# A change to a kernel

A Trainium2 kernel in Tile. Each change is traced through the code before it is run; then its result is given, and at the end why.

## The inputs

From the reference program:

~~~python
D_MODEL = 1024
BATCH = 1
SEQ = 1024
DEPTH = 1
CHUNK = 64
D_MIX = D_MODEL
D_MLSTM = D_MIX // 2
D_POOL = D_MIX - D_MLSTM
N_MLSTM_HEADS = 4
HEAD_DIM = D_MLSTM // N_MLSTM_HEADS
POOL_WINDOWS = (2, 4, 8, 16)
N_POOL_GROUPS = len(POOL_WINDOWS)
POOL_GROUP_DIM = D_POOL // N_POOL_GROUPS
CONV_WIDTH = 4
D_FF = 4 * D_MODEL
OFF_Q = 0
OFF_K = OFF_Q + D_MLSTM
OFF_V = OFF_K + D_MLSTM
OFF_G = OFF_V + D_MLSTM
OFF_O = OFF_G + 2 * N_MLSTM_HEADS
OFF_P = OFF_O + D_MLSTM
D_IN = OFF_P + D_POOL
ALPHA = (2.0 * DEPTH) ** 0.25
BETA = (8.0 * DEPTH) ** -0.25
LN_EPS = 1e-5
kernel_name = "hymba_mlstm_multiscale_pool_deepnorm"
_first_inputs = setup_inputs
_narrow_inputs = setup_inputs
~~~

The reference program's inputs, by name, type and shape:

~~~text
x: float32 [1, 1024, 1024]
w_in: float32 [1, 1024, 2568]
b_gate: float32 [1, 8]
w_conv: float32 [1, 4, 1024]
hn_g: float32 [1, 512]
w_pool: float32 [1, 4, 128, 128]
pool_scale: float32 [1, 512]
w_out: float32 [1, 1024, 1024]
ln1_g: float32 [1, 1024]
ln1_b: float32 [1, 1024]
w_ff1: float32 [1, 1024, 4096]
w_ff2: float32 [1, 4096, 1024]
ln2_g: float32 [1, 1024]
ln2_b: float32 [1, 1024]
~~~

## The kernel

This version passes the check below. Parts that the changes do not touch are left out, as marked.

~~~python
import math
from contextlib import ExitStack
import concourse.bass as bass
import concourse.tile as tile
from concourse import mybir
from concourse._compat import with_exitstack
from concourse.masks import make_identity
F32 = mybir.dt.float32
F32R = mybir.dt.float32r
I32 = mybir.dt.int32
AF = mybir.ActivationFunctionType
ALU = mybir.AluOpType
P = 128
ALPHA = 2.0 ** 0.25
EPS = 1e-5
NEG = -1.0e30
@with_exitstack
def trunk_layer(ctx: ExitStack, tc: tile.TileContext, x, w_in, b_gate, w_conv, hn_g,
                w_pool, pool_scale, w_out, ln1_g, ln1_b, w_ff1, w_ff2, ln2_g, ln2_b, out):
    nc = tc.nc
    pe, act, dve, pool, sp = nc.tensor, nc.scalar, nc.vector, nc.gpsimd, nc.sync
    x, out = x[0], out[0]
    w_in, b_gate, w_conv, hn_g = w_in[0], b_gate[0:1], w_conv[0], hn_g[0:1]
    w_pool, pool_scale, w_out = w_pool[0], pool_scale[0], w_out[0]
    w_ff1, w_ff2 = w_ff1[0], w_ff2[0]
    S, D = x.shape
    DFF = w_ff1.shape[1]
    KB = D // P
    NH = 4
    HT = 512
    TT = HT // P
    OQ, OK, OV, OO, OP = 0, 512, 1024, 1544, 2056
    const = ctx.enter_context(tc.tile_pool(name="const", bufs=1))
    wp = ctx.enter_context(tc.tile_pool(name="wp", bufs=14))
    rawp = ctx.enter_context(tc.tile_pool(name="rawp", bufs=6))
    zp = ctx.enter_context(tc.tile_pool(name="zp", bufs=8))
    small = ctx.enter_context(tc.tile_pool(name="small", bufs=2))
    ps_mm = ctx.enter_context(tc.tile_pool(name="ps_mm", bufs=4, space=bass.MemoryType.PSUM))
    ps_ml = ctx.enter_context(tc.tile_pool(name="ps_ml", bufs=2, space=bass.MemoryType.PSUM))
    ps_tr = ctx.enter_context(tc.tile_pool(name="ps_tr", bufs=2, space=bass.MemoryType.PSUM))
    dram = ctx.enter_context(tc.tile_pool(name="dram", bufs=2, space=bass.MemoryType.DRAM))
    early = ExitStack()
    bigp = early.enter_context(tc.tile_pool(name="bigp", bufs=42))
    cnt = [0]
    anchor, opened = [None], [None]
    def nm(s):
        cnt[0] += 1
        return f"{s}_{cnt[0]}"
    def big(shape, dt=F32, name="b"):
        return bigp.tile(shape, dt, tag="big", name=nm(name))
    def sml(shape, tag, bufs=2):
        return small.tile(shape, F32, tag=tag, name=nm(tag), bufs=bufs)
    def mmps(shape):
        return ps_mm.tile(shape, F32, tag="mm", name=nm("mm"))
    def mlps(shape):
        return ps_ml.tile(shape, F32, tag="ml", name=nm("ml"))
    def trps(shape):
        return ps_tr.tile(shape, F32, tag="tr", name=nm("tr"))
    def split(hi, lo, src):
        cast = act.copy(hi, src)
        dve.tensor_tensor(lo, src, hi.bitcast(F32), ALU.subtract)
        return cast
    def after(ins, anchor, wait=False):
        tc.add_manual_dep(
            ins.ins, anchor.ins.name,
            mybir.DependencyInfo(mybir.DependencyClass.Sync if wait else mybir.DependencyClass.NoSync, mybir.DependencyReason.DATA),
            reason="start of the load")
    def wpiece(src, n):
        raw = rawp.tile([P, 2, n], F32, tag="raw", name=nm("raw"))
        sp.dma_start(raw, src)
        hi = wp.tile([P, 2, n], F32R, tag="w", name=nm("whi"))
        lo = wp.tile([P, 2, n], F32R, tag="w", name=nm("wlo"))
        after(split(hi, lo, raw), opened[0])
        return hi, lo
    def wcols(w, c0, n):
        ps = []
        for i in range(KB // 2):
            src = w[2 * i * P:2 * (i + 1) * P, c0:c0 + n].rearrange("(two p) c -> p two c", p=P)
            ps.append(wpiece(src, n))
        return ps
    def mm3(ps, lh, ll, rh, rl, start, stop, grow=False):
        pe.matmul(ps, lhsT=lh, rhs=rh, start=start, stop=False, skip_group_check=grow)
        pe.matmul(ps, lhsT=lh, rhs=rl, start=False, stop=False, skip_group_check=grow)
        return pe.matmul(ps, lhsT=ll, rhs=rh, start=False, stop=stop, skip_group_check=grow)
    clock = [0]
    tasks = []
    def later(lag, fn):
        tasks.append((clock[0] + lag, len(tasks), fn))
    def tick(n=1):
        for _ in range(n):
            clock[0] += 1
            while True:
                due = [t for t in tasks if t is not None and t[0] <= clock[0]]
                if not due:
                    break
                t = min(due)
                tasks[t[1]] = None
                t[2]()
    ident = const.tile([P, P], F32, name="ident")
    make_identity(nc, ident)
    ones = const.tile([1, P], F32, name="ones")
    pool.memset(ones, 1.0)
    zcol = const.tile([16, 1], F32, name="zcol")
    pool.memset(zcol, 0.0)
    tri = const.tile([P, P], F32, name="tri")
    pool.memset(tri, 1.0)
    pool.affine_select(out=tri, in_=tri, pattern=[[1, P]], compare_op=ALU.is_ge, fill=0.0,
                       base=0, channel_multiplier=-1)
    mask = const.tile([P, P], F32, name="mask")
    pool.memset(mask, 0.0)
    pool.affine_select(out=mask, in_=mask, pattern=[[1, P]], compare_op=ALU.is_ge, fill=NEG,
                       base=0, channel_multiplier=-1)
    rcnt = const.tile([P, 16], F32, name="rcnt")
    for t in range(16):
        pool.memset(rcnt[:, t:t + 1], 1.0 / (t + 1))
    xraw = {}
    def load_x(jp, hc, parts=1):
        raw = rawp.tile([P, 2, 512], F32, tag="raw", name=nm("xraw"))
        n = 2 // parts
        for i in range(0, 2, n):
            sp.dma_start(raw[:, i:i + n, :], x[(2 * jp + i) * P:(2 * jp + i + n) * P, hc * 512:(hc + 1) * 512]
                         .rearrange("(two p) c -> p two c", p=P))
        xraw[jp, hc] = raw
    xT = {}
    def xT_alloc(hf):
        for kb in range(KB):
            if hf == 0:
                t = zp.tile([P, 2, HT], F32R, tag="z", name=nm("xT"))
            elif kb < 3:
                t = wp.tile([P, 2, HT], F32R, tag="w", name=nm("xT"))
            elif kb < 4:
                t = rawp.tile([P, 2, HT], F32R, tag="raw", name=nm("xT"))
            else:
                xT[hf, kb] = (big([P, HT], F32R, "xTh"), big([P, HT], F32R, "xTl"))
                continue
            xT[hf, kb] = (t[:, 0, :], t[:, 1, :])
    def x_turn(hf, j, kp, ps, b):
        raw = xraw[hf * 2 + j, kp // 2]
        for a in range(2):
            kc = (2 * kp + a) % 4
            pe.transpose(ps[:, a, b, :], raw[:, b, kc * P:(kc + 1) * P], ident)
    def x_split(hf, j, kp, ps):
        for a in range(2):
            hi, lo = xT[hf, 2 * kp + a]
            last = split(hi[:, 2 * j * P:(2 * j + 2) * P], lo[:, 2 * j * P:(2 * j + 2) * P],
                         ps[:, a].rearrange("p b t -> p (b t)"))
        return last
    def x_transpose(hf, j, hc):
        for kp in range(2 * hc, 2 * hc + 2):
            ps = trps([P, 2, 2, P])
            for b in range(2):
                x_turn(hf, j, kp, ps, b)
            last = x_split(hf, j, kp, ps)
        return last
    def first_block():
        raws, w = [], []
        load_x(0, 0, 2)
        for i in range(KB // 2):
            raw = rawp.tile([P, 2, 512], F32, tag="raw", name=nm("raw"))
# ... lines 160 to 169 left out
            w.append(tuple(wp.tile([P, 2, 512], F32R, tag="w", name=nm("w")) for _ in range(2)))
            if i == 1:
                load_x(0, 1)
        def w_split(kb):
            i, e = divmod(kb, 2)
            split(w[i][0][:, e], w[i][1][:, e], raws[i][:, e])
        pss = [mmps([P, 512]) for _ in range(2)]
        def rows(kb):
            wh, wl = w[kb // 2]
            for j, ps in enumerate(pss):
                s = slice(j * P, (j + 1) * P)
                anchor[0] = mm3(ps, xT[0, kb][0][:, s], xT[0, kb][1][:, s],
                                wh[:, kb % 2, :], wl[:, kb % 2, :], kb == 0, kb == KB - 1)
        idle = mmps([P, P])
        def spin(n):
            for _ in range(n):
                pe.matmul(idle, lhsT=ident, rhs=ident, start=True, stop=True)
        spin(6)
        turned = [trps([P, 2, 2, P]), mlps([P, 2, 2, P])]
        for b in range(2):
            for kp in range(2):
# ... lines 191 to 195 left out
        for kb in (1, 2, 3):
            w_split(kb)
        rows(0)
        rows(1)
        ps = [trps([P, 2, 2, P]) for _ in range(2)]
        for kp in range(2):
            for b in range(2):
# ... lines 203 to 207 left out
        rows(3)
        for kb in range(4, KB):
            if kb in (5, 6):
                w_split(kb)
# ... lines 212 to 214 left out
            if kb == 5:
                load_small()
            elif kb > 5:
                opened[0] = x_transpose(0, 1, kb - 6)
        return w, pss
    epsc = const.tile([P, 1], F32, name="epsc")
    pool.memset(epsc, EPS)
    bg = const.tile([P, 8], F32, name="bg")
    hng = big([P, 512], name="hng")
    prow = big([36, P], name="prow")
    pcol = const.tile([P, 36], F32, name="pcol")
    wpl = big([P, 4, P], name="wpl")
    wph, wpll = big([P, 4, P], F32R, "wph"), big([P, 4, P], F32R, "wpll")
    def load_small():
        for t, src in ((hng, hn_g.to_broadcast([P, 512])),
                       (prow[0:32, :], w_conv.rearrange("j (b p) -> (j b) p", p=P)),
                       (prow[32:36, :], pool_scale.rearrange("(b p) -> b p", p=P)),
                       (wpl, w_pool.rearrange("g c d -> c g d")),
                       (bg, b_gate.to_broadcast([P, 8]))):
            after(pool.dma_start(t, src), anchor[0], True)
    def small_parameters():
        ps = trps([P, 36])
        pe.transpose(ps, prow, ident[:36, :36])
        dve.tensor_copy(pcol, ps)
        split(wph, wpll, wpl)
    qkc = const.tile([P, 8, 3], F32, name="qkc")
    pc = const.tile([P, 4, 15], F32, name="pc")
    pool.memset(qkc, 0.0)
    pool.memset(pc, 0.0)
    mst = const.tile([1, 4], F32, name="mst")
    pool.memset(mst, 0.0)
    og, v1, qT, kT, gt, yTp, yTm = {}, {}, {}, {}, {}, {}, {}
    def o_evac(c, ps):
        if c < TT:
            og[c] = big([P, 512], name="og")
        else:
            if c % 2 == 0:
                og["pair"] = zp.tile([P, 2, 512], F32, tag="z", name=nm("og"))
            og[c] = og["pair"][:, c % 2, :]
        src = ps
        if c >= TT:
            act.copy(og[c], ps)
            src = og[c]
        def gate():
            after(act.activation(og[c], src, AF.Sigmoid), opened[0])
            pool.tensor_tensor(og[c], og[c], hng, ALU.mult)
        if c < TT:
            gate()
        else:
            later(6, gate)
    def proj_o(hf):
        if hf == 0:
            xT_alloc(0)
            with tc.manual_schedule(engines={mybir.EngineType.Activation, mybir.EngineType.DVE,
                                             mybir.EngineType.PE}):
                w, first = first_block()
        else:
            w, first = wcols(w_in, OO, 512), None
        for jp in range(TT // 2):
            js = (2 * jp, 2 * jp + 1)
            pss = first if hf == 0 and jp == 0 else [mmps([P, 512]) for _ in js]
            for kb in range(KB if pss is not first else 0):
                wh, wl = w[kb // 2]
                for j, ps in zip(js, pss):
                    s = slice(j * P, (j + 1) * P)
                    anchor[0] = mm3(ps, xT[hf, kb][0][:, s], xT[hf, kb][1][:, s],
                                    wh[:, kb % 2, :], wl[:, kb % 2, :], kb == 0, kb == KB - 1)
                if kb == 3:
                    tick()
            for j, ps in zip(js, pss):
                o_evac(hf * TT + j, ps)
            tick()
    def proj_vg(hf):
        w = wcols(w_in, OV, 520)
        gt[hf] = sml([P, TT, 8], "gt")
        for j in range(TT):
            c = hf * TT + j
            s = slice(j * P, (j + 1) * P)
# ... lines 293 to 306 left out
    def chan_mm(hf, w, cbs):
        pss = [mmps([P, HT]) for _ in cbs]
        for kb in range(KB):
            wh, wl = w[kb // 2]
            for cb, ps in zip(cbs, pss):
                s = slice(cb * P, (cb + 1) * P)
                anchor[0] = mm3(ps, wh[:, kb % 2, s], wl[:, kb % 2, s], xT[hf, kb][0], xT[hf, kb][1],
                                kb == 0, kb == KB - 1)
            if kb == 3:
                tick()
        return pss
    def proj_qk(hf, which, w=None):
        w = w or wcols(w_in, (OQ, OK)[which], 512)
        dst = (qT, kT)[which]
        for j in range(TT):
            c = hf * TT + j
            if hf == 0:
                dst[c] = big([P, 4, P], name="qk")
            else:
                if which == 1:
                    qT["pair", c] = zp.tile([P, 2, 4, P], F32, tag="z", name=nm("qk"))
                dst[c] = qT["pair", c][:, which]
        for cp in (0, 2):
            for cb, ps in zip((cp, cp + 1), chan_mm(hf, w, (cp, cp + 1))):
                b = 4 * which + cb
                u = big([P, HT + 3], name="u")
                dve.tensor_copy(u[:, 0:3], qkc[:, b, :])
                act.copy(u[:, 3:], ps)
                if hf == 0:
                    dve.tensor_copy(qkc[:, b, :], u[:, HT:HT + 3])
                a = big([P, HT], name="cv")
                dve.tensor_scalar(a, u[:, 0:HT], pcol[:, b:b + 1], None, op0=ALU.mult)
                for j in range(1, 4):
                    dve.scalar_tensor_tensor(a, u[:, j:j + HT], pcol[:, 8 * j + b:8 * j + b + 1], a,
                                             op0=ALU.mult, op1=ALU.add)
                for j in range(TT):
                    act.activation(dst[hf * TT + j][:, cb, :], a[:, j * P:(j + 1) * P], AF.Silu)
            tick()
        return w
# ... lines 346 to 373 left out
    def pool_map(hf, g, dh, dl):
        yp = mlps([P, HT])
        mm3(yp, wph[:, g, :], wpll[:, g, :], dh, dl, True, True)
        sc = pcol[:, 32 + g:33 + g]
        yh, yl = big([P, HT], F32R, "yph"), big([P, HT], F32R, "ypl")
        act.activation(yh, yp, AF.Copy, scale=sc)
        dve.scalar_tensor_tensor(yl, yp, sc, yh.bitcast(F32), op0=ALU.mult, op1=ALU.subtract)
        yTp[hf, g] = (yh, yl)
    def proj_p(hf):
        w = wcols(w_in, OP, 512)
        for gp in (0, 2):
            for g, ps in zip((gp, gp + 1), chan_mm(hf, w, (gp, gp + 1))):
                d = pool_mean(hf, g, ps)
                later(4, lambda g=g, d=d: pool_map(hf, g, *d))
            tick()
    G = {}
    def gates_stages(hf):
# ... lines 391 to 448 left out
        gs = big([16, 2, P], name="g_gs")
# ... lines 450 to 460 left out
        dr = dram.tile([2, 16, P], F32, tag="bounce", name=nm("bounce"))
        act.dma_start(dr.rearrange("a r t -> r a t"), gs)
        G[hf] = dict(so=so, ep=ep, b=ab, thr=thr, dr=dr)
    def gates(hf):
        st = gates_stages(hf)
        for lag in (0, 2, 3, 5, 6, 8):
            later(lag, lambda: next(st, None))
# ... lines 468 to 473 left out
        for _ in range(3):
# ... lines 475 to 481 left out
    C = big([P, 4, 129], name="C")
    def mlstm_stages(c):
        hf, j = divmod(c, TT)
# ... lines 485 to 497 left out
        ps = mlps([P, 4, P])
# ... lines 499 to 503 left out
        if not last:
# ... lines 505 to 509 left out
            vs = big([P, 4, 129], name="vs")
            pool.tensor_tensor(vs, v, g["ep"][:, 4 * j:4 * j + 4].unsqueeze(2).to_broadcast([P, 4, 129]),
                               ALU.mult)
        yield
        o = big([P, 4, 129], name="o")
        for hp in range(2):
            po = mlps([P, 2, 129])
            for i in range(2):
                h = 2 * hp + i
                if c:
                    pe.matmul(po[:, i, :], lhsT=si[:, h, :], rhs=C[:, h, :], start=True, stop=False)
                pe.matmul(po[:, i, :], lhsT=ng[:, h, :], rhs=v[:, h, :], start=(c == 0), stop=True)
            act.copy(o[:, 2 * hp:2 * hp + 2, :], po)
        if not last:
            for hp in range(2):
                pcl = mlps([P, 2, 129])
                for i in range(2):
                    h = 2 * hp + i
                    pe.matmul(pcl[:, i, :], lhsT=kt[:, h, :], rhs=vs[:, h, :], start=True, stop=True)
                if c == 0:
                    dve.tensor_copy(C[:, 2 * hp:2 * hp + 2, :], pcl)
                else:
                    for i in range(2):
                        h = 2 * hp + i
                        dve.scalar_tensor_tensor(C[:, h, :], C[:, h, :],
                                                 g["so"][:, 4 * j + h:4 * j + h + 1], pcl[:, i, :],
                                                 op0=ALU.mult, op1=ALU.add)
        r, st, mv, w = sml([P, 4], "n_r"), sml([P, 4, 6], "n_st"), sml([P, 4, 2], "n_mv"), sml([P, 4], "n_w")
        den = o[:, :, 128]
        dve.scalar_tensor_tensor(r, den, -1.0, den, op0=ALU.mult, op1=ALU.max)
        dve.tensor_tensor(r, r, g["thr"][:, 4 * j:4 * j + 4], ALU.max)
        dve.reciprocal(r, r)
        for h in range(4):
            dve.bn_stats(st[:, h, :], o[:, h, 0:128])
            dve.bn_aggr(mv[:, h, :], st[:, h, :])
        dve.tensor_tensor(w, mv[:, :, 1], r, ALU.mult)
        dve.tensor_tensor(w, w, r, ALU.mult)
        w = rsqrt_eps(w, 4)
        dve.tensor_tensor(w, w, r, ALU.mult)
        y = big([P, 4, P], name="y")
        for h in range(4):
            dve.tensor_scalar(y[:, h, :], o[:, h, 0:128], mv[:, h, 0:1], w[:, h:h + 1],
                              op0=ALU.subtract, op1=ALU.mult)
        dve.tensor_tensor(y.rearrange("p h d -> p (h d)"), y.rearrange("p h d -> p (h d)"), og[c], ALU.mult)
        yield
        pt = trps([P, 4, P])
        for h in range(4):
            pe.transpose(pt[:, h, :], y[:, h, :], ident)
        yh, yl = big([P, 4, P], F32R, "ymh"), big([P, 4, P], F32R, "yml")
        split(yh, yl, pt)
        yTm[c] = (yh, yl)
    def mlstm(hf):
        for i in range(TT):
            st = mlstm_stages(hf * TT + i)
            for lag in (max(2 * i - 2, 0), 2 * i + (i == 0), 2 * i + 2, min(2 * i + 5, 10)):
                later(lag, lambda st=st: next(st, None))
    def ln_stats(t, n, tag):
        return sml([P, n, 2, 6], f"{tag}_st{n}"), sml([P, n, 2], f"{tag}_mv{n}")
    def ln_rsqrt(v, n):
        s, w, t = (sml([P, n], f"l{n}_{i}") for i in "swt")
        act.activation(s, v, AF.Sqrt, bias=epsc)
        dve.tensor_scalar(w, v, EPS, -0.5, op0=ALU.add, op1=ALU.mult)
        dve.reciprocal(s, s)
        if n == 1:
            dve.scalar_tensor_tensor(t, s, s, w, op0=ALU.mult, op1=ALU.mult)
        else:
            dve.tensor_tensor(t, s, s, ALU.mult)
            dve.tensor_tensor(t, t, w, ALU.mult)
        dve.scalar_tensor_tensor(s, t, 1.5, s, op0=ALU.add, op1=ALU.mult)
        return s
    def ln_apply(zt, mv, i, r, gs, b):
        shift = sml([P, 1], "l_sh", 4)
        dve.scalar_tensor_tensor(shift, mv[:, i, 0:1], -1.0, r, op0=ALU.mult, op1=ALU.mult)
        act.activation(zt, zt, AF.Identity, scale=r, bias=shift)
        if len(gs) == 1:
            dve.tensor_tensor(zt, zt, gs[0], ALU.mult)
        else:
            for e in range(2):
                dve.tensor_tensor(zt[:, e, :], zt[:, e, :], gs[e], ALU.mult)
        pool.dma_start(zt.rearrange("p e c -> p (e c)"), b.to_broadcast([P, 1024]), accum_op=ALU.add)
    z = {}
    zt, ln1 = {}, {}
    def out_proj(e, gs):
        w = wcols(w_out, e * 512, 512)
        if e == 1:
            first_weights()
        for cp in range(0, S // P, 2):
            xr = rawp.tile([P, 2, 512], F32, tag="raw", name=nm("xres"))
            sp.dma_start(xr, x[cp * P:(cp + 2) * P, e * 512:(e + 1) * 512].rearrange("(two p) c -> p two c", p=P))
            pss = [mmps([P, 512]) for _ in range(2)]
            for n, kb in enumerate((4, 5, 6, 7, 0, 1, 2, 3)):
                wh, wl = w[kb // 2]
                for c, ps in zip((cp, cp + 1), pss):
                    hf, j = divmod(c, TT)
                    if kb >= 4:
                        lh, ll = (t[:, j * P:(j + 1) * P] for t in yTp[hf, kb - 4])
                    else:
                        lh, ll = (t[:, kb, :] for t in yTm[c])
                    mm3(ps, lh, ll, wh[:, kb % 2, :], wl[:, kb % 2, :], n == 0, n == KB - 1)
                if n == 3:
                    tick()
            if e == 0:
                ln1[cp] = (small.tile([P, 2, 2, 6], F32, tag="l1_st", name=nm("l1_st"), bufs=4),
                           sml([P, 2, 2], "l1_mv"))
            st, mv = ln1[cp]
            for i, ps in enumerate(pss):
                c = cp + i
                if e == 0:
                    zt[c] = zp.tile([P, 2, 512], F32, tag="z", name=nm("z"))
                    for d in range(2):
                        z[c, d] = zt[c][:, d, :]
                dve.scalar_tensor_tensor(z[c, e], xr[:, i, :], ALPHA, ps, op0=ALU.mult, op1=ALU.add)
                dve.bn_stats(st[:, i, e, :], z[c, e])
            if e == 1:
                for i in range(2):
                    dve.bn_aggr(mv[:, i, :], st[:, i])
                late = cp % TT == 2
                if late:
                    for i, d in ((0, 0), (0, 1), (1, 0), (1, 1)):
                        zs = z[cp + i, d]
                        dve.scalar_tensor_tensor(zs, zs, mv[:, i, 0:1], gs[d], op0=ALU.subtract, op1=ALU.mult)
                r = ln_rsqrt(mv[:, :, 1], 2)
                for i in range(2):
                    if late:
                        for d in range(2):
                            zs = z[cp + i, d]
                            dve.scalar_tensor_tensor(zs, zs, r[:, i:i + 1], gs[2 + d], op0=ALU.mult, op1=ALU.add)
                    else:
                        ln_apply(zt[cp + i], mv, i, r[:, i:i + 1], gs[:2], ln1_b)
            if e == 1 and cp % TT == 2:
                x1_later(cp // TT)
            tick()
    xq = {}
    def x1_transpose(hf, kbs, alloc):
        for kb in kbs:
            if kb % 2 == 0:
                xq[kb // 4, hf, kb % 4 // 2] = alloc()
            t = xq[kb // 4, hf, kb % 4 // 2]
            ps = trps([P, TT, P])
            for j in range(TT):
                pe.transpose(ps[:, j, :], z[hf * TT + j, kb // 4][:, (kb % 4) * P:(kb % 4 + 1) * P], ident)
            act.copy(t[:, kb % 2, :], ps.rearrange("p j t -> p (j t)"))
    def x_second(j):
        for hc in range(2):
            load_x(2 + j, hc)
        if j == 0:
            xT_alloc(1)
        later(1, lambda: x_transpose(1, j, 0))
        later(1, lambda: x_transpose(1, j, 1))
    def rawt(name):
        return rawp.tile([P, 2, 512], F32, tag="raw", name=nm(name))
    def x1_later(hf):
        if hf == 0:
            for i, lag in enumerate((3, 3, 4, 4)):
                later(lag, lambda i=i: x1_transpose(0, (2 * i, 2 * i + 1), lambda: rawt("x1")))
            later(4, first_tokens)
            later(5, lambda: first_weights(2))
    def quad(name="q"):
        return fq.tile([P, 2, 512], F32, tag="q", name=nm(name))
    def opnd(t, last=False):
        pl, tag = (fq, "q") if last else (wp, "w")
        hi = pl.tile([P, 2, 512], F32R, tag=tag, name=nm("oh"))
        lo = pl.tile([P, 2, 512], F32R, tag=tag, name=nm("ol"))
        split(hi, lo, t)
        return hi, lo
    NR = DFF // 1024
    C2 = range(2)
    flip = [0]
    def aux():
        flip[0] ^= 1
        return (mlps, trps)[flip[0]]([P, 512])
    banks = [lambda: mmps([P, 512]), aux]
    def product(L, R, ps, first, outer="k", ms=range(4)):
        steps = [(p, kk) for p in C2 for kk in C2]
        its = [(s, m) for s in steps for m in ms] if outer == "k" else \
            [(s, m) for m in ms for s in steps]
        for (p, kk), m in its:
            s = slice(m * P, (m + 1) * P)
            anchor[0] = mm3(ps[m], L[p][0][:, kk, s], L[p][1][:, kk, s], R[p][0][:, kk, :], R[p][1][:, kk, :],
                            first and p == 0 and kk == 0, p == 1 and kk == 1, not first)
    WQ1 = {1: ((0, 0),), 7: ((0, 0), (1, 0)), 5: ((1, 0), (1, 1)), 6: ((1, 0), (1, 1), (0, 0)),
           3: ((1, 0), (1, 1), (0, 0), (0, 1)), 2: ((0, 1),), 4: ((1, 1),)}
    WQ2 = {1: ((0, 0),), 5: ((0, 0), (0, 1)), 6: ((0, 0), (0, 1), (1, 1)),
           4: ((0, 0), (0, 1), (1, 1), (1, 0)), 3: ((1, 1),), 7: ((1, 1), (0, 1)), 2: ((1, 0),)}
    def w_source(r, ph, q, p):
        if ph == 0:
            f, k = q
            return w_ff1[k * 512 + p * 256:k * 512 + (p + 1) * 256,
                         r * 1024 + f * 512:r * 1024 + (f + 1) * 512].rearrange("(two p) c -> p two c", p=P)
        f, d = q
        r0 = r * 1024 + f * 512 + p * 256
        return w_ff2[r0:r0 + 256, d * 512:(d + 1) * 512].rearrange("(two p) c -> p two c", p=P)
    grown = {}
    def weights(r, ph, i):
        parts = (WQ1, WQ2)[ph][i]
        for p in C2:
            t, have = grown.pop((r, ph, parts[:-1], p), (None, 0)) if len(parts) > 1 else (None, 0)
            if t is None:
                t = quad("w")
                sp.dma_start(t, w_source(r, ph, parts[0], p))
                have = 1
            for q in parts[have:]:
                pool.dma_start(t, w_source(r, ph, q, p), accum_op=ALU.add)
            grown[r, ph, parts, p] = (t, len(parts))
    def operands(r, ph, i, last=False):
        return [opnd(grown[r, ph, (WQ1, WQ2)[ph][i], p][0], last) for p in C2]
    ORDER = ((1, 5, 6, 3, 7, 2, 4), (1, 2, 5, 6, 3, 7, 4))
    CHAIN = {1: 0, 6: 0, 7: 0, 4: 0, 2: 1, 5: 1, 3: 1}
    FIRST = (1, 2, 5)
    jobs = [(r, ph, i) for r in range(NR) for ph in C2
            for i in ORDER[(r, ph) in ((0, 0), (NR - 1, 1))]]
    xs = {}
    xt = {}
    XSRC = {1: (0, 0), 2: (1, 0), 6: (0, 0), 5: "t1", 7: (0, 1), 3: (1, 1), 4: (1, 0)}
    def x_sums(i, p):
        b11, b12, b21, b22 = (xq.get((k, t, p)) for k in C2 for t in C2)
        if i == 5:
            xt[p] = rawt("xt")
            dve.tensor_tensor(xt[p], b11, b12, ALU.subtract)
        elif i == 6:
            dve.scalar_tensor_tensor(b11, xt[p], -1.0, b22, op0=ALU.mult, op1=ALU.subtract)
        elif i == 7:
            dve.tensor_tensor(b12, b22, b12, ALU.subtract)
        elif i == 4:
            dve.scalar_tensor_tensor(b21, b11, -1.0, b21, op0=ALU.mult, op1=ALU.subtract)
    def x_right(r, i):
        res = []
        for p in C2:
            if r == 0:
                x_sums(i, p)
                t = xt[p] if i == 5 else xq[(*XSRC[i], p)]
                res.append(opnd(t))
                d = dram.tile([P, 2, 512], F32, tag=f"xs{i}{p}", name=nm("xs"), bufs=1)
                pool.dma_start(d, t)
                xs[i, p] = d
            else:
                t = rawt("xs")
                after(sp.dma_start(t, xs[i, p]), anchor[0])
                res.append(opnd(t))
        return res
    H = {}
    def h_left(i, last):
        res = []
        for p in C2:
            if i == 5:
                H["s", p] = quad("hs")
                dve.tensor_tensor(H["s", p], H[1, 0, p], H[1, 1, p], ALU.subtract)
                dve.tensor_tensor(H[1, 0, p], H[0, 0, p], H[1, 0, p], ALU.subtract)
            elif i == 6:
                dve.tensor_tensor(H[0, 0, p], H["s", p], H[0, 0, p], ALU.subtract)
            elif i == 3:
                dve.tensor_tensor(H["s", p], H[0, 0, p], H[0, 1, p], ALU.add)
            key = {1: (0, 0), 5: "s", 6: (0, 0), 3: "s", 7: (1, 0), 2: (0, 1), 4: (1, 1)}[i]
            res.append(opnd(H["s", p] if key == "s" else H[(*key, p)], last))
        return res
    firsts = {}
    def first_weights(i=1):
        firsts[i] = []
        for p in C2:
            t = rawt("w")
            sp.dma_start(t, w_source(0, 0, WQ1[i][0], p))
            firsts[i].append(opnd(t))
    def first_tokens():
        firsts["x"] = x_right(0, 1)
    def prep(n):
        r, ph, i = jobs[n]
        if n == 0:
            L, R = firsts[1], firsts["x"]
        elif n == 1:
            L, R = firsts[2], x_right(r, i)
        elif ph == 0:
            L, R = operands(r, ph, i), x_right(r, i)
        else:
            last = n == len(jobs) - 1
            L, R = h_left(i, last), operands(r, ph, i, last)
        k = n + 1 + (n == 0)
        if n != 1 and k < len(jobs):
            weights(*jobs[k])
        return L, R
    def evict1(i, ps):
        for m in range(4):
            p, mm = divmod(m, 2)
            if i in (1, 6, 5):
                key = {1: (0, 0), 6: (1, 0), 5: (1, 1)}[i]
                if mm == 0:
                    H[(*key, p)] = quad("h")
                act.copy(H[(*key, p)][:, mm, :], ps[m])
            elif i in (2, 7, 3):
                t = H[(*{2: (0, 0), 7: (1, 1), 3: (1, 0)}[i], p)]
                dve.tensor_tensor(t[:, mm, :], t[:, mm, :], ps[m], ALU.add)
                if mm:
                    dve.scalar_tensor_tensor(t, t, 0.0, t, op0=ALU.min if i == 7 else ALU.max, op1=ALU.mult)
            else:
                if mm == 0:
                    H[0, 1, p] = quad("h")
                t = H[0, 1, p]
                act.activation(t[:, mm, :], ps[m], AF.Relu, scale=-1.0)
                if mm:
                    dve.tensor_tensor(t, t, t, ALU.mult)
    def evict2(i, ps, r, js=range(4)):
        t, d, sign = {1: (0, 0, 1), 2: (0, 0, 1), 6: (0, 1, -1), 3: (0, 1, 1), 5: (1, 1, 1), 7: (1, 1, -1),
                      4: (1, 0, 1)}[i]
        op = ALU.add if sign == 1 else ALU.subtract
        final = r == NR - 1 and i in (2, 3, 7, 4)
        for j in js:
            c = t * 4 + j
            zs = z[c, d]
            if final:
                if c not in ln2:
                    ln2[c] = sml([P, 8], "l2_sum", 8)
                dve.scalar_tensor_tensor(zs, ps[j], float(sign), zs, op0=ALU.mult, op1=ALU.add,
                                         accum_out=ln2[c][:, d:d + 1])
                if i in (3, 4):
                    finish(c)
            elif r == 0 and i in (1, 6, 5, 4):
                dve.scalar_tensor_tensor(zs, zs, ALPHA, ps[j], op0=ALU.mult, op1=op)
            else:
                dve.tensor_tensor(zs, zs, ps[j], op)
    ln2, gb2 = {}, []
    def finish(c):
        q = ln2[c]
        neg, ss, s, w, u, shift = (q[:, k:k + 1] for k in range(2, 8))
        zf, (g, b) = zt[c], gb2
        dve.tensor_scalar(neg, q[:, 0:1], q[:, 1:2], -1.0 / 1024, op0=ALU.add, op1=ALU.mult)
        act.activation(quad("sq"), zf, AF.Square, bias=neg, accum_out=ss)
        if c >= 5:
            dve.scalar_tensor_tensor(zf, zf, neg, g, op0=ALU.add, op1=ALU.mult)
        act.activation(s, ss, AF.Sqrt, bias=epsc, scale=1.0 / 1024)
        dve.tensor_scalar(w, ss, -0.5 / 1024, -0.5 * EPS, op0=ALU.mult, op1=ALU.add)
        dve.reciprocal(s, s)
        dve.scalar_tensor_tensor(u, s, s, w, op0=ALU.mult, op1=ALU.mult)
        dve.scalar_tensor_tensor(s, u, 1.5, s, op0=ALU.add, op1=ALU.mult)
        if c < 5:
            dve.tensor_tensor(shift, neg, s, ALU.mult)
            act.activation(zf, zf, AF.Identity, scale=s, bias=shift)
            dve.tensor_tensor(zf, zf, g, ALU.mult)
            pool.dma_start(zf, b, accum_op=ALU.add)
            sp.dma_start(out[c * P:(c + 1) * P, :], zf.rearrange("p e c -> p (e c)"))
            return
        for e in C2:
            dve.scalar_tensor_tensor(z[c, e], z[c, e], s, b[:, e, :], op0=ALU.mult, op1=ALU.add)
            (act if c == 7 and e == 0 else pool if c == 5 else sp).dma_start(out[c * P:(c + 1) * P, e * 512:(e + 1) * 512], z[c, e])
    proj_o(0)
    small_parameters()
    proj_p(0)
    proj_vg(0)
    gates(0)
    later(1, lambda: x_second(0))
    later(3, lambda: x_second(1))
    proj_qk(0, 0)
    w_k = proj_qk(0, 1)
    proj_qk(1, 1, w_k)
    later(1, lambda: mlstm(0))
    proj_vg(1)
    gates(1)
    proj_o(1)
    proj_qk(1, 0)
    later(1, lambda: mlstm(1))
    proj_p(1)
    gs1 = [big([P, 512], name="lngb") for _ in range(4)]
    for e in range(4):
        src = (ln1_g, ln1_b)[e // 2][0:1, e % 2 * 512:(e % 2 + 1) * 512]
        after(pool.dma_start(gs1[e], src.to_broadcast([P, 512])), anchor[0])
    out_proj(0, gs1)
    out_proj(1, gs1)
    early.close()
    fq = ctx.enter_context(tc.tile_pool(name="fq", bufs=21, reuse_waits="tile"))
    ready = prep(0)
    open_ps = {}
    for n, (r, ph, i) in enumerate(jobs):
        L, R = ready
        if n == 1:
            x1_transpose(1, range(KB), lambda: quad("x1"))
        if n + 1 < len(jobs):
            ready = prep(n + 1)
        which = CHAIN[i]
        if i in FIRST:
            open_ps[which] = [banks[which ^ ph]() for _ in range(4)]
        ps = open_ps[which]
        if (r, ph, i) == (NR - 1, 1, 5):
            for v in (ln2_g, ln2_b):
                t = quad("lngb")
                after(pool.dma_start(t.rearrange("p e c -> p (e c)"), v.to_broadcast([P, 1024])), anchor[0])
                gb2.append(t)
        fin = r == NR - 1 and ph == 1 and i in (2, 3, 7, 4)
        if n == len(jobs) - 2:
            fs = {i: (L, R), jobs[-1][2]: ready}
            for k, m in ((7, 0), (7, 1), (4, 0), (7, 2), (4, 1), (7, 3), (4, 2), (4, 3)):
                product(*fs[k], ps, False, "m", (m,))
                evict2(k, ps, r, (m,))
            break
        product(L, R, ps, i in FIRST, "m" if fin else "k")
        if ph == 0:
            evict1(i, ps)
        else:
            evict2(i, ps, r)
_INS = ["x", "w_in", "b_gate", "w_conv", "hn_g", "w_pool", "pool_scale", "w_out",
        "ln1_g", "ln1_b", "w_ff1", "w_ff2", "ln2_g", "ln2_b"]
def kernel(**inputs):
    import numpy as _np
    import concourse.bacc as _bacc
    from concourse.bass_utils import run_bass_kernel_spmd as _run
    nc = _bacc.Bacc("TRN2", target_bir_lowering=False, num_devices=1)
    arrays, args = {}, []
    for name in _INS:
        a = _np.ascontiguousarray(inputs[name])
        arrays[f"in_{name}_dram"] = a
        args.append(nc.dram_tensor(f"in_{name}_dram", a.shape, mybir.dt.from_np(a.dtype),
                                   kind="ExternalInput").ap())
    shape = tuple(inputs["x"].shape)
    args.append(nc.dram_tensor("out_0_dram", shape, F32, kind="ExternalOutput").ap())
# ... lines 921 to 925 left out
~~~

## The check

Each version is built for the chip and then run in the instruction-level simulator with its race detector on. The run must end, and the outputs must be finite and agree with the reference within bounds. A version can fail by a data race, a semaphore race, a deadlock, NaN or inf, wrong values, a read of memory that it has not written, or a refusal by the build. The simulator fills memory that was never written with NaN and refuses most reads of bytes that still belong to an earlier tile. Tile gives a tile its slot at its first write; tiles of one tag take their slots in the order in which the code first writes them, while other ready work may be reordered; a deadlock over slots is found when the kernel is built. The race detector takes semaphore waits and drains, with what follows from them, as order. Queue order serves between TensorE's matmuls and transposes, except in the row-tile case below; on another engine it does not order a compute instruction's write after an earlier compute instruction's read, whatever the distance. It also counts as data races, when nothing orders them, two engines on one PSUM bank and 32-partition quadrant, reads included; two matmuls from different row tiles of one tiling mode into one bank and quadrant; and two Pool instructions in which different Q7 cores both read or both write the same 16 partitions, the cores being counted from each operand's start partition. A wait on an engine's compute instruction covers its earlier compute instructions. Most reads of SBUF or PSUM bytes last written under another tensor's name are refused, padding included.

## Change 1, to the kernel above

~~~diff
--- before.py
+++ after.py
@@ -65,7 +65,7 @@
             ins.ins, anchor.ins.name,
             mybir.DependencyInfo(mybir.DependencyClass.Sync if wait else mybir.DependencyClass.NoSync, mybir.DependencyReason.DATA),
             reason="start of the load")
-    def wpiece(src, n):
+    def wpiece(src, n, pool_of=wp):
         raw = rawp.tile([P, 2, n], F32, tag="raw", name=nm("raw"))
         sp.dma_start(raw, src)
         hi = wp.tile([P, 2, n], F32R, tag="w", name=nm("whi"))
@@ -221,20 +221,22 @@
     pool.memset(epsc, EPS)
     bg = const.tile([P, 8], F32, name="bg")
     hng = big([P, 512], name="hng")
-    prow = big([36, P], name="prow")
-    pcol = const.tile([P, 36], F32, name="pcol")
+    prow = big([52, P], name="prow")
+    pcol = const.tile([P, 52], F32, name="pcol")
     wpl = big([P, 4, P], name="wpl")
     wph, wpll = big([P, 4, P], F32R, "wph"), big([P, 4, P], F32R, "wpll")
     def load_small():
         for t, src in ((hng, hn_g.to_broadcast([P, 512])),
                        (prow[0:32, :], w_conv.rearrange("j (b p) -> (j b) p", p=P)),
                        (prow[32:36, :], pool_scale.rearrange("(b p) -> b p", p=P)),
+                       (prow[36:44, :], ln1_g.rearrange("o (b p) -> (o b) p", p=P)),
+                       (prow[44:52, :], ln1_b.rearrange("o (b p) -> (o b) p", p=P)),
                        (wpl, w_pool.rearrange("g c d -> c g d")),
                        (bg, b_gate.to_broadcast([P, 8]))):
             after(pool.dma_start(t, src), anchor[0], True)
     def small_parameters():
-        ps = trps([P, 36])
-        pe.transpose(ps, prow, ident[:36, :36])
+        ps = trps([P, 52])
+        pe.transpose(ps, prow, ident[:52, :52])
         dve.tensor_copy(pcol, ps)
         split(wph, wpll, wpl)
     qkc = const.tile([P, 8, 3], F32, name="qkc")
@@ -561,7 +563,7 @@
     def mlstm(hf):
         for i in range(TT):
             st = mlstm_stages(hf * TT + i)
-            for lag in (max(2 * i - 2, 0), 2 * i + (i == 0), 2 * i + 2, min(2 * i + 5, 10)):
+            for lag in (max(2 * i - 2, 0), 2 * i + (i == 0), 2 * i + 2, 2 * i + 6 if hf else min(2 * i + 5, 10)):
                 later(lag, lambda st=st: next(st, None))
     def ln_stats(t, n, tag):
         return sml([P, n, 2, 6], f"{tag}_st{n}"), sml([P, n, 2], f"{tag}_mv{n}")
@@ -577,30 +579,24 @@
             dve.tensor_tensor(t, t, w, ALU.mult)
         dve.scalar_tensor_tensor(s, t, 1.5, s, op0=ALU.add, op1=ALU.mult)
         return s
-    def ln_apply(zt, mv, i, r, gs, b):
-        shift = sml([P, 1], "l_sh", 4)
-        dve.scalar_tensor_tensor(shift, mv[:, i, 0:1], -1.0, r, op0=ALU.mult, op1=ALU.mult)
-        act.activation(zt, zt, AF.Identity, scale=r, bias=shift)
-        if len(gs) == 1:
-            dve.tensor_tensor(zt, zt, gs[0], ALU.mult)
-        else:
-            for e in range(2):
-                dve.tensor_tensor(zt[:, e, :], zt[:, e, :], gs[e], ALU.mult)
-        pool.dma_start(zt.rearrange("p e c -> p (e c)"), b.to_broadcast([P, 1024]), accum_op=ALU.add)
     z = {}
     zt, ln1 = {}, {}
-    def out_proj(e, gs):
-        w = wcols(w_out, e * 512, 512)
-        if e == 1:
-            first_weights()
-        for cp in range(0, S // P, 2):
+    wo = {}
+    def out_weights(e):
+        wo[e] = []
+        for i in range(KB // 2):
+            src = w_out[2 * i * P:2 * (i + 1) * P, e * 512:(e + 1) * 512].rearrange("(two p) c -> p two c", p=P)
+            wo[e].append(wpiece(src, 512, pool_of=rawp if (e, i) == (0, 1) else wp))
+    def out_proj(hf, e):
+        w = wo[e]
+        for cp in (hf * TT, hf * TT + 2):
             xr = rawp.tile([P, 2, 512], F32, tag="raw", name=nm("xres"))
             sp.dma_start(xr, x[cp * P:(cp + 2) * P, e * 512:(e + 1) * 512].rearrange("(two p) c -> p two c", p=P))
             pss = [mmps([P, 512]) for _ in range(2)]
             for n, kb in enumerate((4, 5, 6, 7, 0, 1, 2, 3)):
                 wh, wl = w[kb // 2]
                 for c, ps in zip((cp, cp + 1), pss):
-                    hf, j = divmod(c, TT)
+                    j = c % TT
                     if kb >= 4:
                         lh, ll = (t[:, j * P:(j + 1) * P] for t in yTp[hf, kb - 4])
                     else:
@@ -623,32 +619,33 @@
             if e == 1:
                 for i in range(2):
                     dve.bn_aggr(mv[:, i, :], st[:, i])
-                late = cp % TT == 2
-                if late:
-                    for i, d in ((0, 0), (0, 1), (1, 0), (1, 1)):
-                        zs = z[cp + i, d]
-                        dve.scalar_tensor_tensor(zs, zs, mv[:, i, 0:1], gs[d], op0=ALU.subtract, op1=ALU.mult)
                 r = ln_rsqrt(mv[:, :, 1], 2)
                 for i in range(2):
-                    if late:
-                        for d in range(2):
-                            zs = z[cp + i, d]
-                            dve.scalar_tensor_tensor(zs, zs, r[:, i:i + 1], gs[2 + d], op0=ALU.mult, op1=ALU.add)
+                    zs = zt[cp + i]
+                    if cp % TT == 2 and i == 1:
+                        dve.tensor_scalar(zs, zs, mv[:, i, 0:1], r[:, i:i + 1],
+                                          op0=ALU.subtract, op1=ALU.mult)
                     else:
-                        ln_apply(zt[cp + i], mv, i, r[:, i:i + 1], gs[:2], ln1_b)
+                        shift = sml([P, 1], "l_sh", 4)
+                        dve.scalar_tensor_tensor(shift, mv[:, i, 0:1], -1.0, r[:, i:i + 1],
+                                                 op0=ALU.mult, op1=ALU.mult)
+                        act.activation(zs, zs, AF.Identity, scale=r[:, i:i + 1], bias=shift)
             if e == 1 and cp % TT == 2:
                 x1_later(cp // TT)
             tick()
     xq = {}
-    def x1_transpose(hf, kbs, alloc):
+    def x1_transpose(hf, kbs, alloc, start=None):
         for kb in kbs:
             if kb % 2 == 0:
                 xq[kb // 4, hf, kb % 4 // 2] = alloc()
             t = xq[kb // 4, hf, kb % 4 // 2]
             ps = trps([P, TT, P])
             for j in range(TT):
-                pe.transpose(ps[:, j, :], z[hf * TT + j, kb // 4][:, (kb % 4) * P:(kb % 4 + 1) * P], ident)
-            act.copy(t[:, kb % 2, :], ps.rearrange("p j t -> p (j t)"))
+                t0 = pe.transpose(ps[:, j, :], z[hf * TT + j, kb // 4][:, (kb % 4) * P:(kb % 4 + 1) * P], ident)
+                if start is not None:
+                    after(t0, start)
+            act.activation(t[:, kb % 2, :], ps.rearrange("p j t -> p (j t)"), AF.Identity,
+                           scale=pcol[:, 36 + kb:37 + kb], bias=pcol[:, 44 + kb:45 + kb])
     def x_second(j):
         for hc in range(2):
             load_x(2 + j, hc)
@@ -660,10 +657,10 @@
         return rawp.tile([P, 2, 512], F32, tag="raw", name=nm(name))
     def x1_later(hf):
         if hf == 0:
-            for i, lag in enumerate((3, 3, 4, 4)):
+            for i, lag in enumerate((7, 7, 8, 8)):
                 later(lag, lambda i=i: x1_transpose(0, (2 * i, 2 * i + 1), lambda: rawt("x1")))
-            later(4, first_tokens)
-            later(5, lambda: first_weights(2))
+            later(8, first_tokens)
+            later(9, lambda: first_weights(2))
     def quad(name="q"):
         return fq.tile([P, 2, 512], F32, tag="q", name=nm(name))
     def opnd(t, last=False):
@@ -679,8 +676,8 @@
         flip[0] ^= 1
         return (mlps, trps)[flip[0]]([P, 512])
     banks = [lambda: mmps([P, 512]), aux]
-    def product(L, R, ps, first, outer="k", ms=range(4)):
-        steps = [(p, kk) for p in C2 for kk in C2]
+    STEPS = [(p, kk) for p in C2 for kk in C2]
+    def product(L, R, ps, first, outer="k", ms=range(4), steps=STEPS):
         its = [(s, m) for s in steps for m in ms] if outer == "k" else \
             [(s, m) for m in ms for s in steps]
         for (p, kk), m in its:
@@ -700,13 +697,15 @@
         r0 = r * 1024 + f * 512 + p * 256
         return w_ff2[r0:r0 + 256, d * 512:(d + 1) * 512].rearrange("(two p) c -> p two c", p=P)
     grown = {}
-    def weights(r, ph, i):
+    def weights(r, ph, i, hold):
         parts = (WQ1, WQ2)[ph][i]
         for p in C2:
             t, have = grown.pop((r, ph, parts[:-1], p), (None, 0)) if len(parts) > 1 else (None, 0)
             if t is None:
                 t = quad("w")
-                sp.dma_start(t, w_source(r, ph, parts[0], p))
+                load = sp.dma_start(t, w_source(r, ph, parts[0], p))
+                if hold is not None:
+                    after(load, hold, True)
                 have = 1
             for q in parts[have:]:
                 pool.dma_start(t, w_source(r, ph, q, p), accum_op=ALU.add)
@@ -747,6 +746,16 @@
                 after(sp.dma_start(t, xs[i, p]), anchor[0])
                 res.append(opnd(t))
         return res
+    gb1 = []
+    def residual(k):
+        if not gb1:
+            t = quad("lngb")
+            after(pool.dma_start(t.rearrange("p e c -> p (e c)"), ln1_g.to_broadcast([P, 1024])), anchor[0])
+            gb1.append(t)
+            return
+        for c in (2 * k - 2, 2 * k - 1):
+            dve.tensor_tensor(zt[c], zt[c], gb1[0], ALU.mult)
+            pool.dma_start(zt[c].rearrange("p e c -> p (e c)"), ln1_b.to_broadcast([P, 1024]), accum_op=ALU.add)
     H = {}
     def h_left(i, last):
         res = []
@@ -784,7 +793,7 @@
             L, R = h_left(i, last), operands(r, ph, i, last)
         k = n + 1 + (n == 0)
         if n != 1 and k < len(jobs):
-            weights(*jobs[k])
+            weights(*jobs[k], ends[n - 3] if 3 <= n <= 6 else None)
         return L, R
     def evict1(i, ps):
         for m in range(4):
@@ -866,21 +875,20 @@
     proj_qk(1, 0)
     later(1, lambda: mlstm(1))
     proj_p(1)
-    gs1 = [big([P, 512], name="lngb") for _ in range(4)]
-    for e in range(4):
-        src = (ln1_g, ln1_b)[e // 2][0:1, e % 2 * 512:(e % 2 + 1) * 512]
-        after(pool.dma_start(gs1[e], src.to_broadcast([P, 512])), anchor[0])
-    out_proj(0, gs1)
-    out_proj(1, gs1)
+    out_weights(0)
+    out_proj(0, 0)
+    out_weights(1)
+    out_proj(0, 1)
+    out_proj(1, 0)
+    first_weights()
+    out_proj(1, 1)
     early.close()
     fq = ctx.enter_context(tc.tile_pool(name="fq", bufs=21, reuse_waits="tile"))
+    open_ps, ends = {}, []
     ready = prep(0)
-    open_ps = {}
     for n, (r, ph, i) in enumerate(jobs):
         L, R = ready
-        if n == 1:
-            x1_transpose(1, range(KB), lambda: quad("x1"))
-        if n + 1 < len(jobs):
+        if n + 1 < len(jobs) and n != 1:
             ready = prep(n + 1)
         which = CHAIN[i]
         if i in FIRST:
@@ -898,9 +906,19 @@
                 product(*fs[k], ps, False, "m", (m,))
                 evict2(k, ps, r, (m,))
             break
-        product(L, R, ps, i in FIRST, "m" if fin else "k")
+        if n == 1:
+            product(L, R, ps, True, "k", (1, 3), STEPS[:3])
+            x1_transpose(1, range(KB), lambda: quad("x1"), anchor[0])
+            ready = prep(2)
+            product(L, R, ps, True, "k", (1, 3), STEPS[3:])
+            product(L, R, ps, True, "k", (0, 2))
+        else:
+            product(L, R, ps, i in FIRST, "m" if fin else "k")
+        ends.append(anchor[0])
         if ph == 0:
             evict1(i, ps)
+            if 2 <= n <= 6:
+                residual(n - 2)
         else:
             evict2(i, ps, r)
 _INS = ["x", "w_in", "b_gate", "w_conv", "hn_g", "w_pool", "pool_scale", "w_out",
~~~

### Trace

1. The diff, hunk by hunk.
 - `wpiece` gains a parameter `pool_of=wp`; the shown lines of its body are context.
 - `prow`, `pcol` and the transpose grow from 36 to 52 rows or columns; `load_small` adds two DMAs into rows 36:44 and 44:52.
 - `mlstm`: the last stage's lag becomes `2 * i + 6` for hf = 1.
 - `ln_apply` goes. `out_weights(e)` fills `wo[e]` (tag "w", 14 slots; tag "raw", 6); `out_proj(hf, e)` covers four chunks.
 - LN1 now only normalises; `x1_transpose` applies gain and bias from `pcol[:, 36+kb]` and `pcol[:, 44+kb]`.
 - `x1_later` lags become 7, 7, 8, 8, 8, 9.
 - `product` gains `steps`; `weights` gains `hold`; `residual` is new (tag "q", `zt`); `ends` is new.
 - The main sequence interleaves `out_weights` and `out_proj`, and job 1 is split around the transposes.

2. Parameter rows. w_conv fills 0:32, pool_scale 32:36, ln1_g 36:44, ln1_b 44:52, so all 52 rows are written before `pe.transpose(ps, prow, ident[:52, :52])`. Row 36+b holds ln1_g[b*128 + p], which becomes column 36+b with feature p on partition p. In `x1_transpose` the turned block has features kb*128+p on partitions, so scale and bias are [P,1] columns in SBUF with the right index. Each partition of the PSUM tile takes 52*4 = 208 bytes, within a bank. Closed.

3. Ticks, to see whether each dictionary entry exists when read. Count from `later(1, lambda: mlstm(1))`. `proj_p(1)` gives ticks 1 to 4, `out_proj(0,0)` 5 to 8, `(0,1)` 9 to 12, `(1,0)` 13 to 16, `(1,1)` 17 to 20. `mlstm(1)` runs at tick 1, so the last stages of chunks 4 to 7 run at 7, 9, 11 and 13. `out_proj(1,0)` reads `yTm[4]` after its tick 13, and `yTm[7]` after 15. The last `pool_map` is queued after tick 3 and runs at 7. `x1_later(0)` is called after tick 11, before 12, so its tasks run at 18, 19 and 20; the last tick is 20. `firsts["x"]` exists before `prep(0)`. Closed.

4. Slots of tag "w". `out_weights(e)` calls `wpiece` four times:
 `wo[e].append(wpiece(src, 512, pool_of=rawp if (e, i) == (0, 1) else wp))`.
 The name suggests that piece (0, 1) takes its pair from `rawp`. Does it? The body is
 `hi = wp.tile([P, 2, n], F32R, tag="w", name=nm("whi"))`
 `lo = wp.tile([P, 2, n], F32R, tag="w", name=nm("wlo"))`.
 `pool_of` appears nowhere in the body, and the diff replaces only the `def` line. Every piece takes two "w" slots. So `wo[0]` has 8 tiles and `wo[1]` has 8, against `bufs=14`. With the parameter honoured the count would be 6 + 8 = 14.

5. Must all 16 be live together? `wo[0]` is read by `out_proj(0, 0)` and `out_proj(1, 0)`. Its pieces 0 to 3 each have a reader in `out_proj(1, 0)`, since `kb // 2` runs through 2, 3, 0, 1. `wo[1]` is first written by `out_weights(1)` and read by `out_proj(0, 1)`, which precedes `out_proj(1, 0)` in the code. In the best case the earlier "w" tiles (the `xT` tiles and the `proj_p(1)` weights) have all been released. Then 8 slots hold `wo[0]` and 6 remain: `wo[1]` pieces 0, 1 and 2 take them. Piece 3's two tiles wait for a `wo[0]` slot, which needs the last reads in `out_proj(1, 0)`.

6. Could the scheduler run `out_proj(1, 0)` first, as ready work? That would free the slots, so the PSUM slots decide it. `pss = [mmps([P, 512]) for _ in range(2)]` draws on tag "mm", 4 slots, first written in code order. `out_proj(0, 1)` makes tiles A, B (cp = 0) and C, D (cp = 2); `out_proj(1, 0)` makes E, F, G and H.
 - A to D must get slots before E. Their first matmuls use kb = 4, piece 2 of `wo[1]`, which is present, so they can be written.
 - Each then needs kb = 6 and 7, piece 3 of `wo[1]`, before its group ends and `dve.scalar_tensor_tensor(z[c, e], xr[:, i, :], ALPHA, ps, ...)` can read it and let its slot go.
 - A to D hold all four "mm" slots; E is behind them. If C or D is not yet written, E may not pass it either.
 So `out_proj(1, 0)` cannot write E, `wo[0]` is not released, and piece 3 of `wo[1]` gets no slot.

7. Does anything else free a "w" slot? The other late "w" users are `opnd` calls in `first_weights()` and `first_tokens`, which come later in code and only take slots. No left-out line can release `wo[0]` while its printed readers in `out_proj(1, 0)` remain. The cycle is closed: piece 3 of `wo[1]` → slot of `wo[0]` → matmuls of `out_proj(1, 0)` → "mm" slot → end of A's group → piece 3 of `wo[1]`.

8. Remaining places, briefly. `ends[n - 3]`: `prep(3)` is called in trip n = 2 with ends of length 2 and reads index 0; `prep(6)` in trip 5 reads index 3 of 5. `ends` is made before `prep(0)`. Closed.
 Job 1: `CHAIN[2] ^ 0` is 1, so `aux` alternates trps, mlps, trps, mlps; products m = 1 and 3 use the "ml" banks first and leave "tr" for the transposes. m = 0 and 2 are first written afterwards. Steps `STEPS[:3]` then `STEPS[3:]` give one start and one stop per bank. Closed.
 `residual` runs in trips 2 to 6: the load, then chunks 0 to 7 in pairs, all traced after the transposes of trip 1 and before the first `evict2` at trip 7. Tile tracks these accesses. Closed.

9. Weighing. The parameter that would have moved two tiles out of "w" is never used, leaving 16 tiles that must coexist in 14 slots, and the four "mm" slots bar the one reordering that could help. This does not depend on the schedule, and nothing found precedes it. The forecast is a deadlock over slots, found when the kernel is built.

Verdict before the run: it deadlocks (chance of passing: 3 in 100).

### Result

The version deadlocked.

~~~text
DeadlockException: Deadlock detected!
Tile whi_577_3208 (needed by I-3210, InstTensorCopy from kernel.py::60) is waiting for a slot of tag 'w' of pool 'wp' (bufs=14); all of that tag's slots are held by whi_494_2847, whi_497_2853, whi_500_2859, whi_503_2865, whi_568_3190, whi_571_3196, whi_574_3202, wlo_495_2848, wlo_498_2854, wlo_501_2860, wlo_504_2866, wlo_569_3191, wlo_572_3197, wlo_575_3203.
Tile w_631_3562 (needed by I-3563, InstDMACopy from kernel.py::779) is waiting for a slot of tag 'raw' of pool 'rawp' (bufs=6); all of that tag's slots are held by raw_576_3206, w_628_3556, xres_579_3212, xres_601_3347, xres_611_3427, xres_621_3496.
Tile mm_612_3429 (needed by I-3431, InstMatmult from kernel.py::82) is waiting for a slot of tag 'mm' of pool 'ps_mm' (bufs=4); all of that tag's slots are held by mm_580_3214, mm_581_3215, mm_602_3349, mm_603_3350.
If the tiles on a line above must be live at the same time, raise bufs= for their tag or give some of them another tag.
  line 939, in kernel: with tile.TileContext(nc) as tc:
~~~

## Trying a fix

Steps 4 to 7 found it: `whi_577_3208` is piece 3 of `wo[1]`, the 14 "w" holders are `wo[0]` and its first three pieces, and `mm_612_3429` is step 6's E. The repair must honour `pool_of`, under tag "raw", so that piece (0, 1) leaves "w".

~~~diff
--- before.py
+++ after.py
@@ -69,6 +69,7 @@
         raw = rawp.tile([P, 2, n], F32, tag="raw", name=nm("raw"))
         sp.dma_start(raw, src)
-        hi = wp.tile([P, 2, n], F32R, tag="w", name=nm("whi"))
-        lo = wp.tile([P, 2, n], F32R, tag="w", name=nm("wlo"))
+        tag = "raw" if pool_of is rawp else "w"
+        hi = pool_of.tile([P, 2, n], F32R, tag=tag, name=nm("whi"))
+        lo = pool_of.tile([P, 2, n], F32R, tag=tag, name=nm("wlo"))
         after(split(hi, lo, raw), opened[0])
         return hi, lo
~~~

Tag "w" then holds 6 + 8 = 14 tiles, so piece 3 of `wo[1]` gets its pair and `out_proj(0, 1)` can end. Tag "raw" keeps two of its six slots until `out_proj(1, 0)` ends; four remain for loads and residual tiles, and the four `x1` tiles follow that release. Sharing the existing tag adds no space. The chief risk is a second fault in the later job sequence, among the 21 "q" slots, which the deadlock hid. Chance of passing: 88 in 100.

The patched version passed the check.

The run confirms that 14 "w" tiles suffice once piece (0, 1) is moved; the patched version was not run on a chip. The second fault feared among the 21 "q" slots did not appear. The patch cures the fault and keeps the whole change. What it gives up is two "raw" slots, held until `out_proj(1, 0)` has read them. Honouring `pool_of` was not the only possible repair, as the try's word "must" has it: the message also allows another tag for some of the tiles, or a larger `bufs` for tag "w", though by the printed shapes two more "w" slots do not fit with the other pools as they are.

## Why change 1 failed

A tile keeps its slot until its last use, so weight sets of one tag that must be live together need slots for their sum, and a pool named in a call counts only if the function reads it. The first half is borne out by the message, which lists the holders and asks for more `bufs` or another tag for tiles that must be live at the same time; the second comes from the code. Before the change, `out_proj(0, gs1)` ran over all chunks before `out_proj(1, gs1)`, so the first set could be released.

On a chip. The build stops while the instructions are being ordered, so no program exists and nothing reaches a chip.

The trace in hindsight. Steps 4 to 6 decided the case and hold: step 4 found the unused `pool_of`, step 5 showed that the tiles must be live together, and step 6 showed that the "mm" slots bar `out_proj(1, 0)` from running early. The message bears out even the best case of step 5. Its second waiting line, tag "raw", was not forecast; the patched version passed with "raw" still at six slots, so it was a consequence. Step 7's list of late "w" users is incomplete: `prep` also reaches `opnd` through `x_right`, `operands` and `h_left`, but later in the code, so its answer stands. The ticks that step 3 gives for the last stages assume how many yields the left-out lines of `mlstm_stages` hold; the verdict rested on no left-out line. The pass bears out that step 8's places hid no second fault that the check finds.

To carry over. When a change adds a parameter that picks a tile's pool, check that the function body reads it. When loops are reordered so that two weight sets are live together, count their tiles against `bufs`, and check whether the slots of other tags, here those in PSUM, let the releasing reader run.
